# A change to a kernel

A Trainium2 kernel in raw Bass. Each change is traced through the code before it is run; then its result is given, and at the end why.

## The inputs

From the reference program:

~~~python
D_MODEL = 1024
BATCH = 1
SEQ = 256
DEPTH = 2
CHUNK = 64
Q_BLOCK = 128
MLA_HEADS = 8
MLA_NOPE = 64
MLA_ROPE = 32
MLA_V = 64
Q_LORA = 384
KV_LORA = 256
ROPE_THETA = 10000.0
SB_HEADS = 8
SB_DIM = 64
C_HEADS = 16
C_DIM = 64
LEFT_CHUNKS = 8
BAND = (LEFT_CHUNKS + 1) * CHUNK
REL_CLIP = 256
D_FF = -(-8 * D_MODEL // (3 * 256)) * 256
EVEN_IN = Q_LORA + KV_LORA + MLA_ROPE + 3 * SB_HEADS * SB_DIM
MIX_EVEN = MLA_HEADS * MLA_V + SB_HEADS * SB_DIM
MIX_ODD = C_HEADS * C_DIM
N_EVEN = (DEPTH + 1) // 2
N_ODD = DEPTH // 2
RMS_EPS = 1e-6
DEPTH_2 = 1
N_META = 16
D_CONV = D_MODEL
CONV_WIDTH = 31
N_HEADS = 8
HEAD_DIM = 128
N_KV_HEADS = 2
N_IDX_HEADS = 8
IDX_DIM = 64
TOPK_MAX = 256
D_FF_2 = 2816
FFN_CONV_WIDTH = 3
EPS = 1e-6
META_BONUS = 1e30
COLS = (
    2 * D_CONV,
    N_HEADS * HEAD_DIM,
    N_KV_HEADS * HEAD_DIM,
    N_KV_HEADS * HEAD_DIM,
    N_IDX_HEADS * IDX_DIM,
    IDX_DIM,
    N_IDX_HEADS,
    2 * D_MODEL,
)
D_IN_PROJ = sum(COLS)
def setup_inputs(seed=0):
    out = dict(first_inputs(seed))
    for name, value in second_inputs(seed + 1).items():
        if name != "x":
            out[name + "_2"] = value
    return out
def setup_inputs(seed=0):
    import zlib
    import numpy as np
    out = dict(_drawn_inputs(seed))
    spreads = {}
    factors = {'ev_g_cq': 5.797,
     'ev_g_ckv': 4.306,
     'od_rel_bias': 9.857,
     'conv_ln_g_2': 2.795,
     'conv_ln_b_2': 8.0,
     'conv_dw_b_2': 8.0,
     'ffn_dw_b_2': 8.0}
    for name, (base, spread) in spreads.items():
        noise = np.random.default_rng([zlib.crc32(name.encode()), seed]).standard_normal(out[name].shape)
        drawn = base * np.exp(spread * noise) if base else spread * noise
        out[name] = __import__('jax').numpy.asarray(drawn.astype(out[name].dtype))
    for name, factor in factors.items():
        out[name] = (out[name] * factor).astype(out[name].dtype)
    return out
~~~

## The kernel

This version passes the check below. Parts that the changes do not touch are left out, as marked.

~~~python
from contextlib import ExitStack
import numpy as np
import concourse.bass as bass
from concourse import mybir
F32 = mybir.dt.float32
F32R = mybir.dt.float32r
BF16 = mybir.dt.bfloat16
ACT = mybir.ActivationFunctionType
ALU = mybir.AluOpType
AX = mybir.AxisListType.X
P = 128
SEQ, D, META = 256, 1024, 16
T1, T2 = SEQ, SEQ + META
KT = D // P
DFF = 2816
FT = DFF // P
UC = 256
UNIT = KT * UC
RING, AHEAD, RAW = 4, 2, 4
# ... lines 20 to 23 left out
DH, KVH, IH, ID = 128, 2, 8, 64
TOPK = min(256, T2 // 4)
CONV_W, CHUNK = 31, 64
# ... lines 27 to 41 left out
def shape_constants():
    def half_rotation(dim):
        r = np.zeros((P, P), np.float32)
        for base in range(0, P, dim):
# ... lines 46 to 49 left out
    def tables(dim, n):
# ... lines 51 to 53 left out
        rows = (np.arange(P) % dim) % half
# ... lines 55 to 70 left out
def wait(eng, sem, value):
    if isinstance(value, int) and value <= 0:
        return
    eng.wait_ge(sem, value)
class Phase:
    def __init__(self, plan, units, body, group=1, dmas=None, peel=0, pairs=4, widths=None, first=0):
        self.u0, self.units, self.body, self.group = plan["units"], units, body, group
        self.turns, self.rest = divmod(units, body)
        self.peel, self.pairs, self.first = peel, pairs, first
# ... lines 80 to 90 left out
    def steps(self, eng):
        looped = self.turns - self.peel if self.turns - self.peel - self.first > 1 else 0
        for i in range(self.first if looped else 0):
            for k in range(self.body):
                yield i, k
        if looped:
            with eng.Fori(self.first, looped) as i:
                for k in range(self.body):
                    yield i, k
        for i in range(looped, self.turns):
            for k in range(self.body):
                yield i, k
        for k in range(self.rest):
            yield self.turns, k
    def unit(self, i, k):
        return i * self.body + (self.u0 + k)
# ... lines 107 to 111 left out
def build(nc, x, ev_w_in, ev_g_cq, ev_w_uq, ev_g_ckv, ev_w_ukv, ev_w_out, od_w_qkv, od_rel_bias,
# ... lines 113 to 118 left out
    def sem(name):
        if name not in sems:
            sems[name] = ctx.enter_context(nc.semaphore(name))
        return sems[name]
    def sb(name, shape, dt=F32, scope=None):
        return (scope or ctx).enter_context(nc.sbuf_tensor(name, shape, dt))
    raw = [sb(f"raw{s}", [P, UNIT]) for s in range(RAW)]
    w_hi = [sb(f"w_hi{s}", [P, UNIT], F32R) for s in range(RING)]
    w_lo = [sb(f"w_lo{s}", [P, UNIT], F32R) for s in range(RING)]
# ... lines 128 to 130 left out
    work = sb("work", [P, KT, T2])
# ... lines 132 to 141 left out
    def c(name):
        at, n = where[name]
        return const[:, at:at + n]
# ... lines 145 to 204 left out
    with ExitStack() as s:
        with ExitStack() as t:
            p4 = sb("p4", [P, 2, META + (META + P) + T2], scope=t)
        with ExitStack() as t:
            rope4 = sb("rope4", [P, 2, T2], scope=t)
        sb("p4_place", [P, 2, META + (META + P) + T2], scope=s)
        stat4 = sb("stat4", [P, 4, 4, 3], scope=s)
        gates = sb("gates", [P, 2 * KT, T2 - META + 2], scope=s)
        q_d = sb("q_d", [P, 8, T2], scope=s)
# ... lines 214 to 220 stand in the diff
        with ExitStack() as t:
            pt4 = sb("pt4", [P, 2, 1024], scope=t)
        qi = sb("qi", [P, IH * ID // P, T2], scope=s)
        ki = sb("ki", [P, T2], scope=s)
        sg4 = sb("sg4", [P, 2, 2, T2], scope=s)
        cin = sb("cin", [P, KT, CONV_W - 1 + T2], scope=s)
        o_meta = sb("o_meta", [META, D], scope=s)
    with ExitStack() as s:
        out_rows = sb("out_rows", [P, 2, D], scope=s)
    flat_work = work[:].rearrange("p a b -> p (a b)")[:, 0:2 * D]
    q_rope, k_rope, rope_t = work[:, 3:5, 0:T1], work[:, 5, 0:T1], work[:, 6:8, 0:T1]
# ... lines 232 to 235 left out
    def dots(n):
        return sg_flat[:, n * 416:(n + 1) * 416]
    above, equal = dots(0), dots(1)
    ps = ctx.enter_context(nc.psum_tensor("ps", [P, 8, 512], F32))
# ... lines 240 to 254 left out
    ph_conv = Phase(plan, 8, 8, pairs=2)
# ... lines 256 to 262 left out
    ph_ffn2 = Phase(plan, 2 * DFF // UC, 4)
    ph_down2 = Phase(plan, 16, 8, group=4, peel=1, widths=DOWN_WIDTHS)
    units = plan["units"]
    landed, widths, count = [], [], [0] * RAW
    for ph in plan["phases"]:
        widths += ph.widths
# ... lines 269 to 276 stand in the diff
            wait(eng, pair_read[n], ph.used_after[n])
    def split_unit(ph, i, k):
        t = ph.u0 + (i * ph.body if isinstance(i, int) else 0) + k + AHEAD
        if isinstance(i, int):
            return (0, t, widths[t]) if t < units else None
        turns = range(ph.turns - ph.peel)
        return i, t, max(widths[t + j * ph.body] for j in turns)
    def split_hi(ph, i, k):
# ... lines 285 to 287 left out
        nc.scalar.wait_ge(raw_landed[t % RAW], turn * (16 * ph.body // RAW) + landed[t])
        wait(nc.scalar, unit_done, turn * ph.body + (t - (RING - 1)))
        if ph is ph_in and t == LATENT:
            for to, of in latent_parts(w_hi[t % RING], raw[t % RAW]):
                a = nc.scalar.activation(to, of, ACT.Copy)
# ... lines 293 to 302 stand in the diff
                a = nc.vector.tensor_tensor(to, of, hi.bitcast(F32), ALU.subtract)
            a.then_inc(lo_done, 1)
            return
        nc.vector.tensor_tensor(w_lo[t % RING][:, 0:n], raw[t % RAW][:, 0:n], w_hi[t % RING][:, 0:n].bitcast(F32),
                                ALU.subtract).then_inc(lo_done, 1)
    LATENT, HALF = 4, UNIT // 2
# ... lines 309 to 321 left out
    def square(src, kt, n):
        nc.scalar.activation(work[:, kt, 0:n], src, ACT.Square).then_inc(sem("sq_done"), 1)
    def norm_act(name, src, nk, cols, dim, split=None):
# ... lines 325 to 328 left out
    def norm_finish_act(name, nk, cols, dim, split=None):
# ... lines 330 to 339 left out
    def norm_round_act(at, nk, n, hi):
        for kt in range(nk):
            nc.scalar.wait_ge(sem("un_done"), at + kt + 1)
            nc.scalar.activation(hi(kt), work[:, kt, 0:n], ACT.Copy).then_inc(sem("xh_done"), 1)
# ... lines 344 to 355 left out
    def fold_squares(name, n):
        for j in (1, 2, 3) if name in LATE else (1, 2):
            nc.gpsimd.wait_ge(sem("sq_done"), norm_at[name][2] + 2 * j + 2)
            wait(nc.gpsimd, sem("sq_folded"), folded[name] + j - 1)
            first = paired(work)[:, 0, :, 0:n]
            nc.gpsimd.tensor_tensor(first, first, paired(work)[:, j, :, 0:n], ALU.add).then_inc(sem("sq_folded"), 1)
# ... lines 362 to 375 left out
    def late_roots(name):
        one = norm_at[name][0]
        nc.scalar.wait_ge(sem("ss_done"), one + 1)
        nc.scalar.activation(log_ms[:, 0:T1], ps[:, 7, 0:T1], ACT.Ln, scale=1.0 / D, bias=eps[:]).then_inc(sem("ln_done"), 1)
        nc.scalar.wait_ge(sem("ln_done"), one + 1)
        nc.scalar.activation(rstd[:, 0:T1], log_ms[:, 0:T1], ACT.Exp, scale=-0.5).then_inc(sem("rstd_done"), 1)
# ... lines 382 to 388 left out
    def norm_dve(name, src, gain, nk, n, split=None, into=None, roots=None):
        one = norm_at[name][0]
        g0 = GAINS[gain[0]][0] + gain[1]
        def lo(kt):
            nc.vector.wait_ge(sem("xh_done"), split_at[name] + kt + 1)
            nc.vector.tensor_tensor(split[1](kt), work[:, kt, 0:n], split[0](kt).bitcast(F32),
                                    ALU.subtract).then_inc(sem("xl_done"), 1)
# ... lines 396 to 411 left out
    NF = CF.stop - CF.start
# ... lines 413 to 420 left out
    def feature_tile(out_ap, s, nk, n, col, xh, xl, x0=0, start=True, stop=True):
        hi, lo = pw(w_hi[s], nk, n), pw(w_lo[s], nk, n)
        return product(out_ap, [(hi[:, kt, col:col + P], lo[:, kt, col:col + P], xh(x0 + kt), xl(x0 + kt))
                                for kt in range(nk)], start, stop)
    def token_tile(out_ap, s, nk, n, cols, xh, xl, x0=0):
        hi, lo = pw(w_hi[s], nk, n), pw(w_lo[s], nk, n)
        return product(out_ap, [(xh(x0 + kt), xl(x0 + kt), hi[:, kt, cols], lo[:, kt, cols])
# ... lines 428 to 434 stand in the diff
    def by_tokens(ph, i, k):
        s, p = begin_unit(ph, i, k)
        for b in range(2):
            mm = token_tile(ps[:, 2 * p + b, 0:UC], s, KT, UC, slice(0, UC),
                            lambda kt: u_hi[:, kt, b * P:(b + 1) * P], lambda kt: u_lo[:, kt, b * P:(b + 1) * P])
        mm.then_inc(unit_done, 1)
    def two_tiles(ph, i, k, n, xh, xl, ready=None):
# ... lines 442 to 467 left out
    class Attention:
# ... lines 469 to 495 left out
        def steps(self, eng):
            looped = self.turns > 2
            for i in range(1 if looped else self.turns):
                for e in range(4):
                    yield i, e
            if looped:
                with eng.Fori(1, self.turns) as i:
                    for e in range(4):
                        yield i, e
        def head(self, i, e, back=0):
            n = i * 4 + (e - back)
            return None if isinstance(n, int) and n < 0 else n
        def S(self, e, b):
            _, nq, keys = self.blocks[b]
            return ps[0:nq, self.s_banks[e % len(self.s_banks)],
                      self.cols[b]:self.cols[b] + sum(n for _, n in keys)]
        def P(self, e, b, key=None):
            _, nq, keys = self.blocks[b]
# ... lines 514 to 516 left out
        def pt_ps(self, e, b, key):
            _, nq, keys = self.blocks[b]
            bank, at = self.tcols[b][key]
            return ps[0:keys[key][1], self.pt_banks[e % len(self.pt_banks)][bank], at:at + nq]
        def PT(self, e, b, key):
            _, nq, keys = self.blocks[b]
# ... lines 523 to 526 left out
        def transposes(self, n, e):
            nc.tensor.wait_ge(sem("at_p"), n + (self.base + 1))
            wait(nc.tensor, sem("at_ptc"), n + (self.base + 1 - len(self.pt_banks)))
# ... lines 530 to 533 left out
        def values(self, n, e, v):
            nc.tensor.wait_ge(sem("at_ptc"), n + (self.base + 1))
            wait(nc.tensor, sem("at_oev"), n + (self.base - 1))
# ... lines 537 to 541 left out
        def pe(self, scores, v, between=None):
            for i, e in self.steps(nc.tensor):
                n = self.head(i, e)
                wait(nc.tensor, sem("at_p"), n + (self.base + 1 - len(self.s_banks)))
                scores(self, i, e, n).then_inc(sem("at_scores"), 1)
# ... lines 547 to 581 left out
        def act(self, scale, src, between=None):
# ... lines 583 to 624 left out
        def dve(self, scale, src, before=None, between=None):
            for i, e in self.steps(nc.vector):
                n = self.head(i, e)
                nc.vector.wait_ge(sem("at_scores"), n + (self.base + 1))
# ... lines 629 to 639 left out
    dsa = Attention("dsa", 8, BLOCKS2, DH, ([4, 5], [[2, 3]], [6, 7]), (p4, pt4, stat4), o_dsa, act_out=True)
# ... lines 641 to 659 left out
    def rope_pe(rot, tiles, n, first, banks):
        for t, x_ap in enumerate(tiles):
            wait(nc.tensor, sem("rope_done"), first + t + 1 - len(banks))
            nc.tensor.matmul(ps[:, banks[(first + t) % len(banks)], 0:n], rot, x_ap, start=True, stop=True)\
                .then_inc(sem("rot_done"), 1)
    def rope_dve(tiles, cos, sin, n, first, tmp, banks):
        def add(t):
            nc.vector.wait_ge(sem("rope_sin"), first + t + 1)
            nc.vector.tensor_tensor(tiles[t], rot(t), tmp[:, (first + t) % 2, 0:n], ALU.add).then_inc(sem("rope_done"), 1)
        def rot(t):
            return ps[:, banks[(first + t) % len(banks)], 0:n]
        for t, x_ap in enumerate(tiles):
            nc.vector.wait_ge(sem("rot_done"), first + t + 1)
            wait(nc.vector, sem("rope_done"), first + t - 1)
            nc.vector.tensor_tensor(tmp[:, (first + t) % 2, 0:n], x_ap, cos, ALU.mult)
            nc.vector.tensor_tensor(rot(t), rot(t), sin, ALU.mult).then_inc(sem("rope_sin"), 1)
            if t:
                add(t - 1)
        add(len(tiles) - 1)
    q_tiles = [q_d[:, t, :] for t in range(8)] + [k_d[:, t, :] for t in range(KVH)]
    idx_tiles = [qi[:, t, :] for t in range(4)] + [ki[:]]
    rope_tiles = [k_rope, q_rope[:, 0, :], q_rope[:, 1, :]]
    FM_STARTS = {16 * k: k for k in range(6)} | {96: 6, 105: 7, 114: 8, 122: 9, 130: 10, 146: 11, 162: 12, 178: 13, 190: 14}
    FM_BANKS = {0: (0, 1), 1: (2, 2), 2: (5, 5), 3: (0, 0), 4: (1, 1), 5: (2, 2), 6: (0, 6), 7: (1, 2), 8: (0, 1), 9: (2, 6),
# ... lines 684 to 692 left out
        for ph, first in ((ph_in, 0), (ph_lat, 6), (ph_b1, 10), (ph_out0, 13)):
# ... lines 694 to 703 left out
        ph, j = fm_unit(k)
# ... lines 705 to 727 left out
    def turn_act(first, n, hi, skip=0):
# ... lines 729 to 740 left out
    def residual_dve(ph, cols, group=1, late=None, roots=None):
# ... lines 742 to 778 left out
    def residual_act(ph, cols, group=1, late=None):
        n = cols.stop - cols.start
        before = 4 * [ph_out0, ph_down0, ph_out1, ph_down1, ph_merge, ph_down2].index(ph)
# ... lines 782 to 816 left out
    def ffn_act(name, ph):
        for i, k in ph.steps(nc.scalar):
# ... lines 819 to 829 left out
            else:
                nc.scalar.wait_ge(pair_read[p], ph.used_before(i, k) + 1)
                nc.scalar.activation(paired(a_hi)[:, j], act_a[:, s], ACT.Copy).then_inc(sem("ffn_hi"), 1)
# ... lines 833 to 836 left out
    def ffn_dve(name, ph):
        for i, k in ph.steps(nc.vector):
# ... lines 839 to 844 left out
            nc.vector.wait_ge(unit_done, ph.unit(i, k) + 1)
# ... lines 846 to 867 left out
    def column_units(w, per):
        def unit(i, k):
            if isinstance(i, int):
                return w[:, (i * per + k) * UC:(i * per + k + 1) * UC].rearrange("(k p) n -> p k n", p=P)
            whole = w.shape[1] // (per * UC)
            return w[:, 0:whole * per * UC].rearrange("(k p) (i m n) -> p k i m n", p=P, m=per, n=UC)[:, :, i, k, :]
        return unit
    def down_units(w):
# ... lines 876 to 882 stand in the diff
    def load(ph, i, k, src, nk=KT, n=UC):
        slot, landed_sem = begin_load(ph, i, k)
        nc.sync.dma_start(pw(slot, nk, n), src).then_inc(landed_sem, 16)
    def load_columns(ph, w):
        src = column_units(w, ph.body)
        for i, k in ph.steps(nc.sync):
            load(ph, i, k, src(i, k))
    def load_turns(ph, first, second):
        a, b = column_units(first, ph.body // 2), column_units(second, ph.body // 2)
        for i, k in ph.steps(nc.sync):
            load(ph, i, k, (a if k % 2 == 0 else b)(i, k // 2))
    def load_down(ph, w):
        src = down_units(w)
# ... lines 896 to 899 left out
    def _(sp):
        def load_rows():
            rows = sem("rows_landed")
            for name, src in (("ffn", g_ffn), ("final", g_final.unsqueeze(0)), ("cq", ev_g_cq),
# ... lines 904 to 907 left out
                nc.sync.dma_start(gain_rows[at:at + n, :], src.rearrange("a (r p) -> (a r) p", p=P)).then_inc(rows, 16)
            taps = ffn_dw_w_2[0]
            nc.sync.dma_start(dw_rows[:, 0, :], taps[0:2].rearrange("w (t p) -> (w t) p", p=P)).then_inc(rows, 16)
            nc.sync.dma_start(dw_rows[0:2 * FT, 1, :], taps[2].rearrange("(t p) -> t p", p=P)).then_inc(rows, 16)
            nc.sync.dma_start(dw_rows[2 * FT:, 1, :], ffn_dw_b_2[0].rearrange("(t p) -> t p", p=P)).then_inc(rows, 16)
            nc.sync.dma_start(conv_rows[:], conv_dw_w_2[0]).then_inc(rows, 16)
# ... lines 914 to 925 left out
        first = b_cols(0, 0)
        nc.sync.dma_start(pw(slot, KT, UC)[:, 0:KT // 2, :], first[:, 0:KT // 2, :]).then_inc(sem("half_landed"), 16)
        nc.sync.dma_start(pw(slot, KT, UC)[:, KT // 2:, :], first[:, KT // 2:, :]).then_inc(landed_sem, 16)
# ... lines 929 to 973 left out
        for r in range(2):
            nc.sync.dma_start(v[:, :, r * ID:(r + 1) * ID], u[:, :, at:at + ID]).then_inc(landed_sem, 16)
        nc.sync.dma_start(v[:, :, 2 * ID:], u[:, :, at + ID:at + ID + IH]).then_inc(landed_sem, 16)
# ... lines 977 to 994 left out
    def _(pool):
        steps = [0]
# ... lines 997 to 1000 left out
        def stick_pad(n):
            s = stick_no(n)
            rows = slice(64 * (n % 2), 64 * (n % 2) + 64)
# ... lines 1004 to 1006 left out
            nc.gpsimd.tensor_copy(q_pad[rows, n % 2, :], q_b[rows, s // 2, :]).then_inc(sem("stick_pad"), 1)
# ... lines 1008 to 1017 left out
        for e, at in enumerate(SPARE_ROW):
            rows = slice(at, at + 32)
# ... lines 1020 to 1026 left out
        pool.wait_ge(sem("rope_done"), 1)
        for e, at in enumerate(ROPE_ROW):
            rows = slice(at, at + 32)
# ... lines 1030 to 1032 left out
        for e, at in enumerate(SPARE_ROW):
            rows = slice(at, at + 32)
# ... lines 1035 to 1037 left out
        def cat(m):
# ... lines 1039 to 1041 left out
            pool.wait_ge(sem("rope_done"), 2 + i)
# ... lines 1043 to 1069 left out
        nc.gpsimd.memset(q_pad_c[:], 0.0).then_inc(sem("zeroed"), 1)
        pool.wait_ge(sem("zeroed"), 1)
# ... lines 1072 to 1076 left out
        def ck_pad(n):
            k = 3 * (n // 4)
            pool.wait_ge(pair_read[ph_qkv.pair(k)], ph_qkv.used_before(0, k) + 1)
            wait(pool, sem("ck_scores"), n - 3)
            rows = slice(64 * (n % 2), 64 * (n % 2) + 64)
            nc.gpsimd.tensor_copy(q_pad_c[rows, n % 4, :], q_c[rows, n // 2, :]).then_inc(sem("ck_pad"), 1)
            pool.wait_ge(sem("ck_pad"), n + 1)
        for n in range(C_H):
            ck_pad(n)
# ... lines 1086 to 1109 stand in the diff
    def _(act):
        act.preload_act_table_set("natural_log_exp_and_others")
        def x_hi(kt):
            act.wait_ge(sem("x_turned"), kt + 1)
            act.wait_ge(sem("mix_ready"), 1)
            g = GAINS["mix"][0] + kt
            nc.scalar.activation(u_hi[:, kt, 0:T1], ps[:, kt, 0:T1], ACT.Copy, scale=gains[:, g:g + 1]).then_inc(sem("xh_done"), 1)
# ... lines 1117 to 1119 left out
        nc.scalar.activation(w_hi[0][:, 0:HALF], raw[0][:, 0:HALF], ACT.Copy).then_inc(sem("half_hi"), 1)
# ... lines 1121 to 1123 left out
        nc.scalar.activation(w_hi[0][:, HALF:], raw[0][:, HALF:], ACT.Copy).then_inc(hi_done, 1)
# ... lines 1125 to 1132 left out
        nc.scalar.activation(x_stat[:, 1, :], x_stat[:, 0, :], ACT.Ln, scale=1.0 / D, bias=eps[:]).then_inc(sem("ln_done"), 1)
        act.wait_ge(sem("ln_done"), 1)
        nc.scalar.activation(rstd_tok[:], x_stat[:, 1, :], ACT.Exp, scale=-0.5).then_inc(sem("rstd_done"), 1)
        def stick_v(k, g):
            ph, j = fm_unit(k)
            act.wait_ge(unit_done, ph.unit(0, j) + 1)
            act.wait_ge(sem("pool_step"), 3)
            act.wait_ge(sem("rstd_done"), 1)
            for b in range(2):
                src = fm_bank(k, b).rearrange("p (j e d) -> p j e d", j=2, e=2)
                for e, v in enumerate(v_s):
                    a = nc.scalar.activation(v[:, b, 2 * g:2 * g + 2, HD * e:HD * e + HD], src[:, :, e, :], ACT.Copy,
                                             scale=rstd_tok[:, b:b + 1])
            a.then_inc(pair_read[ph.pair(j)], 1)
        def lat_q(k):
            act.wait_ge(unit_done, ph_lat.unit(0, k) + 1)
            nc.scalar.activation(q_nope[:, 2 * k:2 * k + 2, :], half_bank(FM_BANKS[6 + k][0]), ACT.Copy)
            nc.scalar.activation(q_rope[:, k, :], ps[:, FM_BANKS[6 + k][1], 0:T1], ACT.Copy).then_inc(pair_read[ph_lat.pair(k)], 1)
        def lat_k_even():
            act.wait_ge(unit_done, ph_lat.unit(0, 2) + 1)
# ... lines 1153 to 1156 left out
        def lat_v():
            act.wait_ge(unit_done, ph_lat.unit(0, 3) + 1)
            for b in range(2):
                src = ps[:, FM_BANKS[9][b], :].rearrange("p (j e d) -> p j e d", j=4, e=2)
# ... lines 1161 to 1163 left out
        def softplus_log(n):
# ... lines 1165 to 1169 left out
            nc.scalar.activation(st[:, 1, :], st[:, 0, :], ACT.Exp, scale=-1.0).then_inc(sem("st_exp"), 1)
# ... lines 1171 to 1184 left out
        def fm_copies(n):
            act.wait_ge(sem("fm_pt"), n + 1)
            wait(act, sem("fm_o"), n - 1)
            nc.scalar.activation(pt1[:, n % 2, :], ps[:, 5, 0:CK_W], ACT.Copy).then_inc(sem("fm_ptc"), 1)
        def fm_out_hi(j):
            act.wait_ge(sem("fm_o"), 2 * j + 2)
            nc.scalar.activation(o_hi[:, OUT0_ORDER[j], :], ps[:, 7, 0:T1], ACT.Copy).then_inc(sem("xh_done"), 1)
# ... lines 1192 to 1238 left out
        def out_squares(j):
            for t in range(2):
                nc.scalar.activation(paired(work)[:, j, t, 0:T1], paired(h)[:, j, t, C1], ACT.Square).then_inc(sem("sq_done"), 1)
# ... lines 1242 to 1253 left out
        def ck_v(k):
            g, p = k // 3, ph_qkv.pair(k)
            act.wait_ge(unit_done, ph_qkv.unit(0, k) + 1)
            act.wait_ge(sem("v_zeroed"), 2)
            act.wait_ge(sem("tok_copied"), 1)
            for b in range(2):
                src = qkv_banks(k)[:, b, :].rearrange("p (j e d) -> p j e d", j=2, e=2)
                for e, v in enumerate((v_even, v_odd)):
                    a = nc.scalar.activation(v[:, b, 2 * g:2 * g + 2, HD * e:HD * e + HD], src[:, :, e, :], ACT.Copy,
                                             scale=rstd_tok[:, b:b + 1])
# ... lines 1264 to 1272 left out
        def ck_copies(n):
            act.wait_ge(sem("ck_pt"), n + 1)
            wait(act, sem("ck_o"), n - 1)
            nc.scalar.activation(pt3[:, n % 2, :], ps[:, 5, 0:CK_W], ACT.Copy).then_inc(sem("ck_ptc"), 1)
        def ck_out_hi(j):
            act.wait_ge(sem("ck_o"), 2 * j + 2)
            nc.scalar.activation(o3_hi[:, j, :], ps[:, 6 + j % 2, 0:T1], ACT.Copy).then_inc(sem("xh_done"), 1)
# ... lines 1280 to 1316 left out
        def first_tap(j):
            up = 2 * j + 1
            act.wait_ge(pair_read[ph_conv.pair(up)], ph_conv.used_before(0, up) + 1)
            act.wait_ge(sem("zeroed"), 4)
# ... lines 1321 to 1326 left out
        for i, k in ph_conv.steps(act):
# ... lines 1328 to 1330 left out
            if k % 2 == 0:
                p = ph_conv.pair(k)
                act.wait_ge(unit_done, ph_conv.unit(i, k) + 1)
                wait(act, pair_read[ph_conv.pair(k + 1)], ph_conv.used_before(i, k + 1))
                nc.scalar.activation(sg4[:, (k // 2) % 2], pair_ap(p, T2), ACT.Sigmoid).then_inc(pair_read[p], 1)
        for i, k in ph_idx.steps(act):
# ... lines 1337 to 1340 left out
            act.wait_ge(unit_done, ph_idx.unit(i, k) + 1)
# ... lines 1342 to 1345 left out
            else:
                a = nc.scalar.activation(qi[:, 2 * (k - 1):2 * k, :], pair_ap(p, T2), ACT.Copy)
            a.then_inc(pair_read[p], 1)
        for i, k in ph_proj.steps(act):
            split_hi(ph_proj, i, k)
            p = ph_proj.pair(k)
            act.wait_ge(unit_done, ph_proj.unit(i, k) + 1)
            if k < 4:
                a = nc.scalar.activation(q_d[:, 2 * k:2 * k + 2, :], pair_ap(p, T2), ACT.Copy)
            elif k == 4:
                a = nc.scalar.activation(k_d[:], pair_ap(p, T2), ACT.Copy)
            else:
# ... lines 1358 to 1368 stand in the diff
            p = ph_gate.pair(k)
            act.wait_ge(unit_done, ph_gate.unit(i, k) + 1)
            nc.scalar.activation(paired(gates)[:, k], pair_ap(p, NF), ACT.Sigmoid).then_inc(pair_read[p], 1)
        act.preload_act_table_set("natural_log_exp_and_others")
        def gate_b(n):
            if n % 2 and n // 2 < ph_gate_b.units:
                split_hi(ph_gate_b, 0, n // 2)
            elif n and n % 2 == 0:
                gate_b_out(n // 2 - 1)
        def gate_b_out(g):
            act.wait_ge(unit_done, ph_gate_b.unit(0, g) + 1)
            nc.scalar.activation(paired(gates)[:, ph_gate.units + g], pair_ap(0, NF), ACT.Copy).then_inc(pair_read[0], 1)
# ... lines 1381 to 1386 left out
        for i, k in ph_wo.steps(act):
            split_hi(ph_wo, i, k)
            if k == 1:
                for kt in range(KT):
                    act.wait_ge(sem("ln_centred"), kt + 1)
                    nc.scalar.activation(cin[:, kt, 0:NF], work[:, kt, 0:NF], ACT.Square).then_inc(sem("ln_sq"), 1)
        act.wait_ge(sem("ln_var"), 1)
        nc.scalar.activation(log_ms[:, 0:NF], ps[:, 6, 0:NF], ACT.Ln, scale=1.0 / D, bias=eps[:]).then_inc(sem("ln_log"), 1)
        act.wait_ge(sem("ln_log"), 1)
        nc.scalar.activation(rstd[:, 0:NF], log_ms[:, 0:NF], ACT.Exp, scale=-0.5).then_inc(sem("ln_rstd"), 1)
# ... lines 1397 to 1401 left out
        act.wait_ge(unit_done, ph_wo.unit(0, 3) + 1)
        for kt in range(KT):
            act.wait_ge(sem("ln_silu"), kt + 1)
            nc.scalar.activation(u_hi[:, kt, 0:NF], work[:, kt, 0:NF], ACT.Copy).then_inc(sem("xh_done"), 1)
        splits_act(ph_pw)
        act.wait_ge(unit_done, ph_pw.unit(0, 3) + 1)
        for j in range(4):
            act.wait_ge(sem("pw_added"), j + 1)
            nc.scalar.activation(paired(u_hi)[:, j, :, 0:NF], paired(work)[:, j, :, 0:NF], ACT.Copy).then_inc(sem("xh_done"), 2)
# ... lines 1411 to 1413 left out
        def f2_hi(j, s):
            act.wait_ge(sem("f2_mul"), j + 3)
            nc.scalar.activation(paired(a_hi)[:, j], act_a[:, s], ACT.Copy).then_inc(sem("ffn_hi"), 1)
        for i, k in ph_ffn2.steps(act):
# ... lines 1418 to 1421 left out
            act.wait_ge(unit_done, ph_ffn2.unit(i, k) + 1)
            act.wait_ge(sem("f2_mul"), j + 1)
            for t in range(2):
                tile = j * 2 + (t + (k % 2) * FT)
                dst = (cva if k % 2 == 0 else cvb)[:, s, t, :]
                a = nc.scalar.activation(dst, ps[:, 2 * p + t, 0:T1], ACT.Identity,
                                         scale=ffn_dw[:, 0, bass.ds(tile, 1)], bias=ffn_dw[:, 1, bass.ds(tile + 2 * FT, 1)])
            a.then_inc(sem("f2_tap0"), 1)
            if k % 2:
                first = ph_ffn2.pair(k - 1)
                act.wait_ge(pair_read[first], ph_ffn2.used_before(i, k - 1) + 1)
# ... lines 1433 to 1443 left out
    def _(pe):
# ... lines 1445 to 1454 left out
        def row_turns():
# ... lines 1456 to 1458 left out
            rows = 4 * FT
# ... lines 1460 to 1587 left out
        for k in range(4):
# ... lines 1589 to 1596 left out
                        pe.wait_ge(sem("rope_done"), 1)
# ... lines 1598 to 1610 left out
            else:
                pe.wait_ge(sem("rope_done"), 3)
                hi, lo = pw(w_hi[s], 2, 512), pw(w_lo[s], 2, 512)
                for b in range(2):
                    rows = slice(b * P, (b + 1) * P)
# ... lines 1616 to 1774 left out
        for i, k in ph_proj.steps(pe):
            if k < 5:
                two_tiles(ph_proj, i, k, T2, uh, ul)
            else:
                s, p = begin_unit(ph_proj, i, k)
                for x0, dst in ((META, ps[:, 2 * p, 0:UC]), (META + P, ps[:, 2 * p + 1, 0:UC]),
                                (0, ps[:, 2 * p, UC:2 * UC])):
                    mm = token_tile(dst, s, KT, UC, slice(0, UC), lambda kt: u_hi[:, kt, x0:x0 + P],
                                    lambda kt: u_lo[:, kt, x0:x0 + P])
                mm.then_inc(unit_done, 1)
# ... lines 1785 to 1799 stand in the diff
            two_tiles(ph_gate, i, k, NF, uh_f, ul_f)
# ... lines 1801 to 1816 stand in the diff
        def dsa_values(n, e, b, key):
            kv = (n // 4) if isinstance(n, int) else n // 4
            return v_d[0:BLOCKS2[b][2][key][1], key, kv * DH:(kv + 1) * DH]
        def gate_b_unit(n):
            if n % 2 and n // 2 < ph_gate_b.units:
                two_tiles(ph_gate_b, 0, n // 2, NF, uh_f, ul_f)
        dsa.pe(dsa_scores, dsa_values, gate_b_unit)
        pe.wait_ge(sem("at_oev"), dsa.base + 8)
# ... lines 1825 to 1827 left out
        def channel_sums(j):
            pe.wait_ge(sem("conv_tap"), 2 * (CONV_W - 1) * (j + 1))
# ... lines 1830 to 1859 left out
    def _(dve):
# ... lines 1861 to 1889 left out
        dve.wait_ge(hi_done, 1)
        nc.vector.tensor_tensor(w_lo[0][:, HALF:], raw[0][:, HALF:], w_hi[0][:, HALF:].bitcast(F32), ALU.subtract)\
            .then_inc(lo_done, 1)
# ... lines 1893 to 1919 left out
        def x_scaled(out_ap, src, half=True):
            return nc.vector.tensor_tensor(out_ap, src, x_root[:].unsqueeze(1).to_broadcast([P, 2, T1]) if half else x_root[:], ALU.mult)
        def evict(k):
            ph, j = fm_unit(k)
            dve.wait_ge(unit_done, ph.unit(0, j) + 1)
# ... lines 1925 to 2011 left out
        def out0_added(j):
            dve.wait_ge(unit_done, ph_out0.unit(0, j) + 1)
# ... lines 2014 to 2032 left out
        def ck_qk(k):
            p = ph_qkv.pair(k)
            dve.wait_ge(unit_done, ph_qkv.unit(0, k) + 1)
# ... lines 2036 to 2040 left out
        def ck_maxima(n):
# ... lines 2042 to 2053 left out
            nc.vector.tensor_scalar(stat3[:, n % 4, 1, :], stat3[:, n % 4, 0, :], -1.0, None, ALU.mult).then_inc(sem("ck_neg"), 1)
# ... lines 2055 to 2077 left out
        def out1_added(j):
            p = ph_out1.pair(j)
            dve.wait_ge(unit_done, ph_out1.unit(0, j) + 1)
            for t in range(2):
                hv = paired(h)[:, j, t, C1]
                nc.vector.tensor_tensor(hv, hv, out1_bank(j, t), ALU.add).then_inc(pair_read[p] if t else sem("half_added"), 1)
# ... lines 2084 to 2101 left out
        conv_steps = [0]
        def conv(steps):
            for _ in range(steps):
                j, w = divmod(conv_steps[0], CONV_W - 1)
                if j == KT // 2:
                    return
                conv_steps[0] += 1
                w += 1
                if w == 1:
                    dve.wait_ge(sem("first_tap"), j + 1)
                for tile in (2 * j, 2 * j + 1):
# ... lines 2113 to 2124 stand in the diff
                dve.wait_ge(pair_read[gate], ph_conv.used_before(i, k - 1) + 1)
                nc.vector.tensor_tensor(paired(cin)[:, k // 2, :, CONV_W - 1:], pair_ap(p, T2), sg4[:, (k // 2) % 2],
# ... lines 2127 to 2133 stand in the diff
            links[0] += 1
            ins.then_inc(sem("vector_link"), 1)
            conv(steps)
            dve.wait_ge(sem("vector_link"), links[0])
        def top_round(r):
            src = acc if r == 0 else left
            for b, lo, hi in spans:
                a = nc.vector.max(top8[:, b - 1, :], src[:, lo:hi])
            link_conv(a, r % 2)
            if r < rounds:
                for b, lo, hi in spans:
                    a = nc.vector.match_replace(left[:, lo:hi], top8[:, b - 1, :], src[:, lo:hi], LOWEST)
                link_conv(a, 1)
# ... lines 2147 to 2155 stand in the diff
                    wait(dve, sem("idx_acc"), n)
                    for b, lo, hi in spans:
                        if n == 0:
                            a = nc.vector.tensor_scalar(acc[:, lo:hi], dots(0)[:, lo:hi], wi[:, b, 0:1], None, ALU.mult)
                        else:
                            a = nc.vector.scalar_tensor_tensor(out=acc[:, lo:hi], in0=dots(n % 2)[:, lo:hi],
                                                               scalar=wi[:, b, n:n + 1], in1=acc[:, lo:hi],
                                                               op0=ALU.mult, op1=ALU.add)
                    a.then_inc(sem("idx_acc"), 1)
                dve.wait_ge(sem("idx_acc"), IH)
                for lo, hi in ((META, 144), (288, 416)):
                    nc.vector.tensor_tensor(acc[:, lo:hi], acc[:, lo:hi], c("seen_mask"), ALU.add)
                nc.vector.memset(acc[:, 0:META], BONUS)
                link_conv(nc.vector.memset(acc[:, 144:144 + META], BONUS), 1)
            if k >= 4:
                for r in range(2 * (k - 4), 2 * (k - 4) + 2):
                    top_round(r)
        for i, k in ph_gate.steps(dve):
# ... lines 2174 to 2182 stand in the diff
            nc.vector.tensor_scalar(above[:, lo:hi], acc[:, lo:hi], thr, None, ALU.is_gt)
            a = nc.vector.tensor_scalar(equal[:, lo:hi], acc[:, lo:hi], thr, None, ALU.is_equal)
        link(a)
        for b, lo, hi in spans:
            nc.vector.reduce_sum(need[:, b - 1:b], above[:, lo:hi], AX)
            a = nc.vector.tensor_tensor_scan(left[:, lo:hi], wide_ones[:, 0:hi - lo], equal[:, lo:hi], 0.0, ALU.mult, ALU.add)
        link(a)
        link(nc.vector.tensor_scalar(need[:], need[:], -1.0, float(TOPK), ALU.mult, ALU.add))
# ... lines 2191 to 2209 left out
        for i, k in ph_wo.steps(dve):
            split_lo(ph_wo, i, k)
            if k == 3:
                dve.wait_ge(sem("ln_rstd"), 1)
                for kt in range(KT):
                    nc.vector.tensor_tensor(work[:, kt, 0:NF], work[:, kt, 0:NF], rstd[:, 0:NF], ALU.mult).then_inc(sem("ln_scaled"), 1)
            p = ph_wo.pair(k)
            dve.wait_ge(unit_done, ph_wo.unit(i, k) + 1)
            dve.wait_ge(sem("gates_b"), 1)
            hv = paired(gates)[:, 4 + k]
            nc.vector.tensor_tensor(hv, pair_ap(p, NF), hv, ALU.mult).then_inc(pair_read[p], 1)
# ... lines 2221 to 2233 left out
        for i, k in ph_pw.steps(dve):
            split_lo(ph_pw, i, k)
            p = ph_pw.pair(k)
            dve.wait_ge(unit_done, ph_pw.unit(i, k) + 1)
# ... lines 2238 to 2249 left out
        for i, k in ph_ffn2.steps(dve):
# ... lines 2251 to 2255 left out
            dve.wait_ge(sem("f2_tap0"), ph_ffn2.unit(i, k) - ph_ffn2.u0 + 1)
            for w in (1, 2):
                for t in range(2):
                    tile = j * 2 + (t + (k % 2) * FT)
                    tap = ffn_dw[:, 0, bass.ds(tile + 2 * FT, 1)] if w == 1 else ffn_dw[:, 1, bass.ds(tile, 1)]
                    a = nc.vector.scalar_tensor_tensor(out=cv[:, s, t, :], in0=ps[:, 2 * p + t, w:w + T1], scalar=tap,
                                                       in1=cv[:, s, t, :], op0=ALU.mult, op1=ALU.add)
                if w == 1:
                    a.then_inc(sem("f2_tap1"), 1)
                    dve.wait_ge(sem("f2_tap1"), ph_ffn2.unit(i, k) - ph_ffn2.u0 + 1)
            a.then_inc(pair_read[p], 1)
            if k % 2:
# ... lines 2268 to 2270 left out
                nc.vector.tensor_tensor(act_a[:, s], act_g[:, s], cvb[:, s], ALU.mult).then_inc(sem("f2_mul"), 1)
# ... lines 2272 to 2300 left out
~~~

## The check

Each version is built for the chip and then run in the instruction-level simulator with its race detector on. The run must end, and the outputs must be finite and agree with the reference within bounds. A version can fail by a data race, a semaphore race, a deadlock, NaN or inf, wrong values, a read of memory that it has not written, or a refusal by the build. The simulator fills memory that was never written with NaN and refuses most reads of bytes that still belong to an earlier tile. The race detector takes semaphore waits and drains, with what follows from them, as order. Queue order serves between TensorE's matmuls and transposes, except in the row-tile case below; on another engine it does not order a compute instruction's write after an earlier compute instruction's read, whatever the distance. It also counts as data races, when nothing orders them, two engines on one PSUM bank and 32-partition quadrant, reads included; two matmuls from different row tiles of one tiling mode into one bank and quadrant; and two Pool instructions in which different Q7 cores both read or both write the same 16 partitions, the cores being counted from each operand's start partition. A wait on an engine's compute instruction covers its earlier compute instructions. Most reads of SBUF or PSUM bytes last written under another tensor's name are refused, padding included.

## Change 1, to the kernel above

~~~diff
--- before.py
+++ after.py
@@ -214,7 +214,7 @@
         k_d = sb("k_d", [P, KVH, T2], scope=s)
         v_d = sb("v_d", [P, 3, KVH * DH], scope=s)
         wi = sb("wi", [P, 3, IH], scope=s)
-        q_cur = sb("q_cur", [P, 2, T2], scope=s)
+        ki_half = sb("ki_half", [P, 2, T2], scope=s)
         pick = sb("pick", [P, 416], BF16, scope=s)
         top8 = sb("top8", [P, 2, 8], scope=s)
         need = sb("need", [P, 2], scope=s)
@@ -269,8 +269,10 @@
         for n, d in enumerate(ph.dmas):
             count[(ph.u0 + n) % RAW] += 16 * d
             landed.append(count[(ph.u0 + n) % RAW])
+    pool_units = [ph_conv.u0 + n for n in range(3, 17, 2)]
     raw_landed = [sem(f"raw_landed{n}") for n in range(RAW)]
     hi_done, lo_done, unit_done = sem("hi_done"), sem("lo_done"), sem("unit_done")
+    pool_lo_done = sem("pool_lo_done")
     pair_read = [sem(f"pair_read{n}") for n in range(4)]
     def pairs_read(eng, ph):
         for n in range(4):
@@ -293,10 +295,26 @@
             a.then_inc(hi_done, 1)
             return
         nc.scalar.activation(w_hi[t % RING][:, 0:n], raw[t % RAW][:, 0:n], ACT.Copy).then_inc(hi_done, 1)
+    def wait_lo(eng, u, first=0):
+        if isinstance(u, int):
+            if u in pool_units:
+                eng.wait_ge(pool_lo_done, pool_units.index(u) + 1)
+                return
+            first = u
+        wait(eng, lo_done, u + (1 - sum(t < first for t in pool_units)))
+    def split_lo_pool(t):
+        nc.gpsimd.wait_ge(hi_done, t + 1)
+        for piece in range(4):
+            cols = slice(piece * UNIT // 4, (piece + 1) * UNIT // 4)
+            a = nc.gpsimd.tensor_tensor(w_lo[t % RING][:, cols], raw[t % RAW][:, cols], w_hi[t % RING][:, cols].bitcast(F32),
+                                        ALU.subtract)
+        a.then_inc(pool_lo_done, 1)
     def split_lo(ph, i, k):
         if (u := split_unit(ph, i, k)) is None:
             return
         turn, t, n = u
+        if t in pool_units:
+            return
         nc.vector.wait_ge(hi_done, turn * ph.body + (t + 1))
         if ph is ph_in and t == LATENT:
             for (to, of), (hi, _) in zip(latent_parts(w_lo[t % RING], raw[t % RAW]), latent_parts(w_hi[t % RING], raw[t % RAW])):
@@ -428,7 +446,7 @@
                                 for kt in range(nk)])
     def begin_unit(ph, i, k):
         s = (ph.u0 + k) % RING
-        nc.tensor.wait_ge(lo_done, ph.unit(i, k) + 1)
+        wait_lo(nc.tensor, ph.unit(i, k), ph.u0)
         if k % ph.group == 0:
             wait(nc.tensor, pair_read[ph.pair(k)], ph.used_before(i, k))
         return s, ph.pair(k)
@@ -876,7 +894,8 @@
         v = w.rearrange("(k p) (i g n) -> p k i g n", p=P, g=2, n=UC)
         return lambda i, g, r: v[:, DOWN_KT[r][0]:DOWN_KT[r][0] + DOWN_KT[r][1], i, g, :]
     def begin_load(ph, i, k):
-        wait(nc.sync, lo_done, ph.unit(i, k) - (RAW - 1))
+        if not isinstance(i, int) or ph.unit(i, k) >= RAW:
+            wait_lo(nc.sync, ph.unit(i, k) - RAW, ph.u0)
         nc.sync.sem_inc(sem("slot_taken"), 1)
         s = (ph.u0 + k) % RAW
         return raw[s], raw_landed[s]
@@ -1086,24 +1105,11 @@
         fold_squares("ffn1", T1)
         fold_squares("final", T1)
         pairs_read(pool, ph_down1)
-        for n, t in enumerate((cin[:, :, 0:CONV_W - 1], stat4[:], q_cur[:])):
+        for n, t in enumerate((cin[:, :, 0:CONV_W - 1], stat4[:], ki_half[:])):
             nc.gpsimd.memset(t, 0.0).then_inc(sem("zeroed"), 1)
             pool.wait_ge(sem("zeroed"), 2 + n)
-        pool.wait_ge(sem("rope_done"), 8)
-        for n in range(IH):
-            e = n % 2
-            rows = slice(64 * e, 64 * e + 64)
-            wait(pool, sem("idx_pad"), n)
-            wait(pool, sem("idx_scored"), n - 1)
-            nc.gpsimd.tensor_copy(q_cur[rows, e, :], qi[rows, n // 2, :]).then_inc(sem("idx_pad"), 1)
-        pool.wait_ge(sem("idx_scored"), IH)
-        pool.wait_ge(sem("idx_pad"), IH)
-        pool.wait_ge(sem("rope_done"), 18)
-        for i, e in dsa.steps(pool):
-            n = dsa.head(i, e)
-            wait(pool, sem("at_scores"), n + (dsa.base - 1))
-            wait(pool, sem("pad_done"), n + dsa.base)
-            nc.gpsimd.tensor_copy(q_cur[:, e % 2, :], q_d[:, n, :]).then_inc(sem("pad_done"), 1)
+        for t in pool_units:
+            split_lo_pool(t)
         fold_squares("ffn2", NF)
         fold_squares("final2", T1)
     @block.scalar
@@ -1358,11 +1364,17 @@
                 nc.scalar.activation(v_d[0:META, 0, :], ps[0:META, 2 * p, UC:2 * UC], ACT.Copy)
                 a = nc.scalar.activation(v_d[:, 1:3, :], pair_ap(p, UC), ACT.Copy)
             a.then_inc(pair_read[p], 1)
+            if k == 1:
+                act.wait_ge(sem("rope_done"), 8)
+                act.wait_ge(sem("zeroed"), 6)
+                for e in range(2):
+                    rows = slice(64 * e, 64 * e + 64)
+                    nc.scalar.activation(ki_half[rows, e, :], ki[rows, :], ACT.Copy).then_inc(sem("idx_pad"), 1)
             if k == 2:
                 for n in range(IH):
                     act.wait_ge(sem("idx_scored"), n + 1)
                     wait(act, sem("idx_acc"), n - 1)
-                    nc.scalar.activation(dots(n % 2), ps[:, 6 + n % 2, 0:416], ACT.Relu, scale=ID ** -0.5)\
+                    nc.scalar.activation(dots(n % 2), ps[:, 4 + n % 2, 0:416], ACT.Relu, scale=ID ** -0.5)\
                         .then_inc(sem("idx_relu"), 1)
         for i, k in ph_gate.steps(act):
             split_hi(ph_gate, i, k)
@@ -1785,15 +1797,16 @@
             if k == 0:
                 pairs_read(pe, ph_idx)
                 pairs_read(pe, ph_conv)
-                rope_pe(c("rot64"), idx_tiles, T2, 3, [4, 5, 6, 7])
+                rope_pe(c("rot64"), idx_tiles, T2, 3, [4, 5])
             if k == 2:
                 pe.wait_ge(sem("rope_done"), 8)
+                pe.wait_ge(sem("idx_pad"), 2)
                 for n in range(IH):
                     e = n % 2
-                    pe.wait_ge(sem("idx_pad"), n + 1)
                     wait(pe, sem("idx_relu"), n - 1)
-                    nc.tensor.matmul(ps[:, 6 + e, 0:144], q_cur[:, e, META:META + P], ki[:, 0:144], start=True, stop=True)
-                    nc.tensor.matmul(ps[:, 6 + e, 144:416], q_cur[:, e, META + P:T2], ki[:], start=True, stop=True)\
+                    qh, kh = qi[:, n // 2, :], ki_half[:, e, :]
+                    nc.tensor.matmul(ps[:, 4 + e, 0:144], qh[:, META:META + P], kh[:, 0:144], start=True, stop=True)
+                    nc.tensor.matmul(ps[:, 4 + e, 144:416], qh[:, META + P:T2], kh, start=True, stop=True)\
                         .then_inc(sem("idx_scored"), 1)
         uh_f, ul_f = (lambda kt: u_hi[:, kt, CF]), (lambda kt: u_lo[:, kt, CF])
         for i, k in ph_gate.steps(pe):
@@ -1801,16 +1814,17 @@
             if k < len(Q_ROPES):
                 pairs_read(pe, ph_proj)
                 pe.wait_ge(sem("idx_relu"), IH)
+                pe.wait_ge(sem("conv_tap"), 2 * 2 * (CONV_W - 1))
                 lo, hi = Q_ROPES[k]
                 rope_pe(c("rot128"), q_tiles[lo:hi], T2, 8 + lo, [4, 5, 6, 7])
         pairs_read(pe, ph_gate)
         pe.wait_ge(sem("rope_done"), 18)
         pe.wait_ge(sem("pick_ready"), 1)
+        pe.wait_ge(sem("conv_tap"), 2 * 2 * (CONV_W - 1))
         def dsa_scores(att, i, e, n):
-            pe.wait_ge(sem("pad_done"), n + (att.base + 1))
             for b, (q0, nq, keys) in enumerate(att.blocks):
                 end = keys[-1][0] + keys[-1][1]
-                nc.tensor.matmul(att.S(e, b), q_cur[:, e % 2, q0:q0 + nq], k_d[:, i, 0:end], start=True, stop=False)
+                nc.tensor.matmul(att.S(e, b), q_d[:, n, q0:q0 + nq], k_d[:, i, 0:end], start=True, stop=False)
                 mask = seen_b[0:META, 0:META] if b == 0 else pick[:, 0:144] if b == 1 else pick[:, 144:416]
                 mm = nc.tensor.matmul(att.S(e, b), ident_b[0:nq, 0:nq], mask, start=False, stop=True)
             return mm
@@ -2113,12 +2127,18 @@
                     src, tap = cin[:, tile, w + CF.start:w + CF.stop], conv_w[:, tile, w:w + 1]
                     if w > 1:
                         dve.wait_ge(sem("conv_tap"), (j * (CONV_W - 1) + w - 1) * 2 + tile % 2 - 1)
-                    nc.vector.scalar_tensor_tensor(out=work[:, tile, 0:NF], in0=src, scalar=tap, in1=work[:, tile, 0:NF],
-                                                   op0=ALU.mult, op1=ALU.add).then_inc(sem("conv_tap"), 1)
+                    elif j:
+                        dve.wait_ge(sem("conv_tap"), j * (CONV_W - 1) * 2 + tile % 2 - 1)
+                    kept, summed = work[:, tile, 0:NF], ps[:, 6 + tile % 2, 0:NF]
+                    if j >= 2:
+                        summed = kept
+                    nc.vector.scalar_tensor_tensor(out=kept if w == CONV_W - 1 else summed, in0=src, scalar=tap,
+                                                   in1=kept if w == 1 else summed, op0=ALU.mult, op1=ALU.add)\
+                        .then_inc(sem("conv_tap"), 1)
         for i, k in ph_conv.steps(dve):
             split_lo(ph_conv, i, k)
             if k >= 2:
-                conv(5 if k in (4, 6) else 4)
+                conv(4 if k % 2 == 0 else 6)
             if k % 2:
                 p, gate = ph_conv.pair(k), ph_conv.pair(k - 1)
                 dve.wait_ge(unit_done, ph_conv.unit(i, k) + 1)
@@ -2127,7 +2147,7 @@
                                         ALU.mult).then_inc(pair_read[p], 1)
         for i, k in ph_idx.steps(dve):
             split_lo(ph_idx, i, k)
-            conv(4)
+            conv(6 if k == 1 else 4)
         spans = ((1, 0, 144), (2, 144, 416))
         rounds = (TOPK - 1) // 8
         def link_conv(ins, steps):
@@ -2147,9 +2167,9 @@
         for i, k in ph_proj.steps(dve):
             split_lo(ph_proj, i, k)
             if k < 4:
-                conv(6 if k == 1 else 4)
+                conv(4 if k < 3 else 6)
             if k == 0:
-                rope_dve(idx_tiles, c("cos64"), c("sin64"), T2, 3, rope4, [4, 5, 6, 7])
+                rope_dve(idx_tiles, c("cos64"), c("sin64"), T2, 3, rope4, [4, 5])
             if k == 2:
                 for n in range(IH):
                     dve.wait_ge(sem("idx_relu"), n + 1)
@@ -2174,9 +2194,13 @@
             split_lo(ph_gate, i, k)
             for r in range(4 + 2 * k, min(6 + 2 * k, rounds + 1)):
                 top_round(r)
+            while conv_steps[0] < 2 * (CONV_W - 1):
+                conv(1)
             if k < len(Q_ROPES):
                 lo, hi = Q_ROPES[k]
                 rope_dve(q_tiles[lo:hi], c("cos128"), c("sin128"), T2, 8 + lo, rope4, [4, 5, 6, 7])
+        while conv_steps[0] < 2 * (CONV_W - 1):
+            conv(1)
         last = (TOPK - 1) % 8
         for b, lo, hi in spans:
             thr = top8[:, b - 1, last:last + 1]
~~~

### Trace

1. The hunks in order.
- `q_cur` becomes `ki_half`, same shape [128, 2, 272].
- `pool_units` is conv.u0 + 3, 5, 7, 9, 11, 13, 15. The semaphore `pool_lo_done` is new.
- `wait_lo` and `split_lo_pool` are new, and `split_lo` skips the Pool units.
- `begin_unit` and `begin_load` use `wait_lo`.
- The Pool block loses the index and DSA padding copies. `idx_pad` loses its Pool producer and `pad_done` disappears. The third memset targets `ki_half`.
- ACT writes `ki_half` at proj k=1, behind `rope_done` 8 and `zeroed` 6. Index scores move from banks 6, 7 to 4, 5.
- PE ropes the index tiles in [4, 5], takes `ki_half` and `qi` as score operands, and adds two `conv_tap` 120 waits. DSA scores read `q_d` directly.
- DVE conv accumulates in banks 6, 7 for j < 2, with new step counts and `while` drains.

2. Unit counts. The old DVE increment for unit u brought `lo_done` to u+1. With c = conv.u0, units up to c+2 still do so, and c+3 is skipped. Unit c+4 brings it to c+4, and `wait_lo(c+4)` asks c+4+1−1 = c+4. Unit c+16 asks c+17−7 = c+10, and ten of c..c+16 belong to DVE. For register-valued units, `first = ph.u0` subtracts 0 before conv and 7 in a phase after proj, which suits ph_ffn2. In `begin_load`, subtracting RAW names exactly the unit that last used the raw slot. The counts agree.

3. Pool split data. `nc.gpsimd.wait_ge(hi_done, t + 1)` covers the landed raw slot and, through ACT's `unit_done` wait of t−3, PE's last read of that w_lo slot. `pool_lo_done` comes after four 512-column pieces on disjoint columns, the same cores on the same partitions. Could a Pool unit be narrow? The narrow index unit holds 2·64+8 columns and is idx k=0, offset 8, which is even. Offset 9 is idx k=1 and 11, 13, 15 are proj k=0, 2, 4, if idx has three units as its k-1 indexing into `qi` suggests. All operands are in SBUF. Whether a Pool op may write F32R, the Trainium skill does not say.

4. Is Pool free in time? Before the loop it waits on `pairs_read(pool, ph_down1)` and its own memsets, all earlier work. Unit c+3 is wanted at conv k=3, after its hi split at conv k=1. No cycle there.

5. Conv in PSUM. For j=0, w=1, `summed` is bank 6 or 7 and `kept` is SBUF; w=2..29 read and write the bank, and w=30 writes `kept`. One PSUM input, fp32 output, NF=258 columns: legal. At j=1, w=1, tile 2 waits for 60−1 = 59, the last tap of tile 0; tile 3 waits for 60. That orders the reuse. For w=2, tile 0 waits for 1. At j=2, both names are SBUF.

6. Who else is in banks 6, 7 then? `ph_conv` has `pairs=2`, hence banks 0 to 3. Index ropes and scores moved to 4, 5. Gate ropes use 4..7, but PE first waits for `conv_tap` 120 = 2·2·30, which DVE reaches before its own rope. The pair layout of `ph_idx` is in left-out lines, so a clash there is undecided.

7. Conv pace. Conv k=2..7 gives 4+6+4+6+4+6 = 30 steps, j=0 complete. Idx gives 4+6+4 = 14, total 44. Proj k=0..2 gives 56, the link adds one, and k=3 crosses step 60 into j=2. `first_tap` must have run for j=1 by idx k=0 and for j=2 by proj k=3. Its call sites are left out. DVE would stall after its `split_lo`, which leaves ACT the units it needs for a while.

8. Rope with two banks. Tile t waits for `rope_done` at first+t−1, which is tile t−2's add, made by DVE at tile t−1. t=2: 4, reached after tiles 0 and 1 rotate. No cycle. Score n=0 into bank 4 follows `rope_done` 8.

9. Scores. `qi[:, n // 2, :]` over 128 rows against `ki_half[:, e, :]`, zero outside rows 64e..64e+63, gives head n's dot product, because `ki` holds the key twice. Both `idx_pad` increments are now ACT's, and PE waits for 2. DSA: `rope_done` 18 precedes the reads of `q_d`. The removed `pad_done` waits left with their increments.

10. Is `ki_half`'s zero half ordered before ACT's copies, and can that wait be met? ACT runs `act.wait_ge(sem("zeroed"), 6)`. The printed increments of `zeroed` are the `q_pad_c` memset, followed by `pool.wait_ge(sem("zeroed"), 1)`, and the three memsets of the loop, followed by `pool.wait_ge(sem("zeroed"), 2 + n)`. That pairs 1 with the first, then 2, 3, 4 with `cin`, `stat4` and `ki_half`. The total is 4. `first_tap` in the passing code waits for 4, which fits that total too.

11. Could the base be 3 instead? Then `cin` would bring 4, matching `first_tap` tightly, and `ki_half` 6. But Pool's own waits 2 + n would then be passed before the memsets they follow had finished, and in the old code the `q_cur` copies would have had no wait on its memset. Lines 1072 to 1076 of Pool are left out; the V zeroing is counted under a different name, `v_zeroed`. No printed line supplies a fifth or sixth increment, and Pool's printed tail after the loop adds none.

12. Consequence if the total is 4. ACT stops at proj k=1. It never writes `ki_half`, `idx_pad` stays 0, and PE stops at proj k=2 on `pe.wait_ge(sem("idx_pad"), 2)`. ACT's hi splits stop, so Pool stops on `hi_done`, and DVE stops on `idx_relu`. Nothing moves again.

13. Weighing. Split counts, bank reuse, rope and scores hold. The `ph_idx` banks and `first_tap` timing rest on unseen lines. On the printed increments the `zeroed` 6 wait is unreachable on every schedule, so the forecast is a hang at proj k=1 on ACT. The doubt is the few hidden Pool lines, which could hold two more increments.

Verdict before the run: it deadlocks (chance of passing: 46 in 100).

### Result

The version deadlocked.

~~~text
DeadlockException: Deadlock detected!
simulate(): machine quiescent with 48 timeline(s) still parked — deadlock:
  core 0 I-11540: parked on SemWait { wait: SyncWait { sync_type: semaphore, id: 177, ant_name: Some("idx_relu"), wait_mode: sem_ge_imm, wait_value: Some(1), wait_reg: None }, receive_overhead_ns: 7 }
  core 0 I-2227: parked on SemWait { wait: SyncWait { sync_type: semaphore, id: 138, ant_name: Some("zeroed"), wait_mode: sem_ge_imm, wait_value: Some(6), wait_reg: None }, receive_overhead_ns: 8 }
  core 0 I-524: parked on SemWait { wait: SyncWait { sync_type: semaphore, id: 107, ant_name: Some("pool_lo_done"), wait_mode: sem_ge_imm, wait_value: Some(7), wait_reg: None }, receive_overhead_ns: 0 }
  core 0 I-7634: parked on SemWait { wait: SyncWait { sync_type: semaphore, id: 174, ant_name: Some("idx_pad"), wait_mode: sem_ge_imm, wait_value: Some(2), wait_reg: None }, receive_overhead_ns: 29 }
[cut]
~~~

## Trying a fix

Steps 10 and 12 found this. The message's `zeroed` 6 is ACT's wait at proj k=1, against a total of 4; `idx_pad` 2 is PE's, `idx_relu` 1 DVE's, and `pool_lo_done` 7 likely SP's load behind unit c+15. The message is cut.

~~~diff
--- before.py
+++ after.py
@@ -1367,5 +1367,5 @@
             if k == 1:
                 act.wait_ge(sem("rope_done"), 8)
-                act.wait_ge(sem("zeroed"), 6)
+                act.wait_ge(sem("zeroed"), 4)
                 for e in range(2):
                     rows = slice(64 * e, 64 * e + 64)
~~~

The `ki_half` memset brings the fourth increment of `zeroed`, so the wait is reachable and still orders the zero fill before ACT's two copies; `idx_pad` then reaches 2 and the chain opens. A hidden increment in the left-out Pool lines could make 4 too small and show a race. Everything after proj k=1 runs for the first time: conv sums in banks 6 and 7, and direct `q_d` scores. Their printed counts hold, so passing is more likely than not. Chance of passing: 73 in 100.

The patched version passed the check.

The pass confirms that four increments suffice for ACT's copies and that later work completes; it says nothing of a run on a chip, which was not made. The patch cures the fault and gives up no part of the change. The forecast's "Everything after proj k=1 runs for the first time: conv sums in banks 6 and 7" is false of those sums: they start at conv k=2.

## Why change 1 failed

The rule comes from the code's counts: a wait on a counting semaphore must ask for no more than its increments supply, and for enough to include the write it guards. Pool waits out each memset before the next, so the increment that ends the count can only be that of `ki_half`.

Before the change, Pool both cleared `q_cur` and filled it, and its own `pool.wait_ge(sem("zeroed"), 2 + n)` ordered the two. The fill of `ki_half` moved to ACT, whose copies Pool's own waits alone do not order.

A chip would hang as well (not run): the Trainium skill's page on debugging hangs lists unsatisfiable semaphore waits as a usual cause.

The trace in hindsight. Steps 10 and 12 decided it and hold. Step 11 rightly rejected a base of 3, since Pool's waits of 2 + n would then pass before their memsets finished. Step 12 did not name the stopped wait on `pool_lo_done`, which follows from its stop of Pool.

Step 3's unit layout was inferred from the `k-1` indexing into `qi`. Steps 6 and 7 left the `ph_idx` banks and the `first_tap` call sites open, and step 11 left a few Pool lines unseen. The deadlock settles that those Pool lines do not bring the count to 6. The pass of the patched version shows the bank, pace and F32R doubts harmless in the check, but settles nothing about the chip.

To carry over. When a change adds a wait on a counting semaphore from another engine, total every increment of that semaphore up to the needed write, and use the producer's own following waits to fix the base of the count.
